# A change to a kernel

A Trainium2 kernel in raw Bass. Each change is traced through the code before it is run; then its result is given, and at the end why.

## The inputs

From the reference program:

~~~python
D_MODEL = 1024
BATCH = 1
SEQ = 256
DEPTH = 1
CTX_LEN = 256
GRID_W = 64
D_CONV = 1024
CONV_W = 3
N_Q_HEADS = 8
N_KV_HEADS = 2
HEAD_DIM = 128
GROUP = N_Q_HEADS // N_KV_HEADS
ROPE_THETA = 10000.0
D_FF = 2816
Q_BLOCK = 128
EPS = 1e-6
N_MOD = 9
Q_W = N_Q_HEADS * HEAD_DIM
KV_W = N_KV_HEADS * HEAD_DIM
PIECE_WIDTHS = (D_CONV, D_CONV, D_CONV, Q_W, KV_W, KV_W, 2 * D_MODEL)
D_IN = int(sum(PIECE_WIDTHS))
SPLITS = tuple(int(s) for s in np.cumsum(PIECE_WIDTHS)[:-1])
DEPTH_2 = 2
CHUNK = 64
A_HEADS = 4
A_WIDTH = D_MODEL
A_HEAD_DIM = A_WIDTH // A_HEADS
CONV_WIDTH = 4
B_HEADS = 8
B_WIDTH = D_MODEL
B_HEAD_DIM = B_WIDTH // B_HEADS
SB_BLOCK = 128
POOL_WINDOWS = (2, 4, 8, 16)
C_GROUPS = len(POOL_WINDOWS)
C_WIDTH = 2 * D_MODEL
C_GROUP_DIM = C_WIDTH // C_GROUPS
N_EVEN = (DEPTH_2 + 1) // 2
N_ODD = DEPTH_2 // 2
EVEN_SPLITS = [A_WIDTH] * 5 + [A_HEADS] * 2 + [B_WIDTH] * 4
EVEN_IN = sum(EVEN_SPLITS)
EVEN_OUT = A_WIDTH + B_WIDTH
ODD_IN = 2 * C_WIDTH
def setup_inputs(seed=0):
    out = dict(first_inputs(seed))
    for name, value in second_inputs(seed + 1).items():
        if name != "x":
            out[name + "_2"] = value
    return out
def setup_inputs(seed=0):
    import zlib
    import numpy as np
    out = dict(_drawn_inputs(seed))
    spreads = {}
    factors = {'q_norm_g': 8.0,
     'k_norm_g': 8.0,
     'post_norm_g_2': 2.909,
     'bias_i_2': 64.0,
     'head_norm_g_2': 4.2}
    for name, (base, spread) in spreads.items():
        noise = np.random.default_rng([zlib.crc32(name.encode()), seed]).standard_normal(out[name].shape)
        drawn = base * np.exp(spread * noise) if base else spread * noise
        out[name] = __import__('jax').numpy.asarray(drawn.astype(out[name].dtype))
    for name, factor in factors.items():
        out[name] = (out[name] * factor).astype(out[name].dtype)
    return out
~~~

## The kernel

This version passes the check below. Parts that the changes do not touch are left out, as marked.

~~~python
from contextlib import ExitStack
import numpy as np
import concourse.bass as bass
from concourse import mybir
F32 = mybir.dt.float32
F32R = mybir.dt.float32r
ALU = mybir.AluOpType
ACT = mybir.ActivationFunctionType
AX = mybir.AxisListType.X
D = 1024
T = 256
DFF = 2816
EPS = 1e-6
NEG = -1e30
WR = 6
SR = 4
LOOK = 3
NS = 6
LANES = 3
LAG = 2
VEC = {}
_at = 0
for _name, _n in (("n1", 8), ("n2", 8), ("n3", 8), ("fin", 8), ("pre0", 8), ("pre1", 8), ("post0", 8),
                  ("post1", 8), ("hn", 8), ("conv", 24), ("bmod", 72), ("cqk", 64), ("psc", 16),
                  ("qg", 1), ("kg", 1), ("c", 16), ("bi", 1), ("bf", 1)):
    VEC[_name] = (_at, _at + _n)
    _at += _n
NVEC = _at
CON = {}
_at = 0
for _name, _n in (("id", 128), ("one", 128), ("perm", 128), ("tri", 128), ("m01", 128), ("nst", 128),
                  ("nca", 128), ("sel", 512), ("cos", 256), ("sin", 256), ("cnt", 26), ("eps", 1),
                  ("hot", 16)):
    CON[_name] = (_at, _at + _n)
    _at += _n
NCON = _at
def constants():
    c = np.zeros((128, NCON), np.float32)
    def put(name, a):
        c[:, CON[name][0]:CON[name][0] + a.shape[1]] = a
# ... lines 41 to 64 left out
    put("cnt", np.tile(np.array(cnt, np.float32)[None, :], (128, 1)))
# ... lines 66 to 71 left out
class Queue:
    def __init__(self, sem):
        self.sem, self.n, self.ops, self.seen = sem, 0, [], {}
    def wait(self, toks):
        for s, v in toks:
            if self.seen.get(id(s), 0) < v:
                self.seen[id(s)] = v
                self.ops.append(lambda e, s=s, v=v: e.wait_ge(s, v))
    def __call__(self, fn, *toks, mark=True):
        self.wait(toks)
        if not mark:
            self.ops.append(fn)
            return None
        self.n += 1
        self.ops.append(lambda e, s=self.sem: fn(e).then_inc(s, 1))
        return (self.sem, self.n)
    def now(self):
        return (self.sem, self.n)
    def play(self, e):
        for op in self.ops:
            op(e)
class Ring:
    def __init__(self, aps, free=()):
        self.aps, self.n, self.free = aps, 0, [list(free) for _ in aps]
    def take(self):
        n = len(self.aps)
        i = next((self.n + j) % n for j in range(n) if self.free[(self.n + j) % n] is not None)
        self.n = i + 1
        free = self.free[i]
        self.free[i] = None
        return i, self.aps[i], free
    def give(self, i, *toks):
        self.free[i] = list(toks)
class Act:
    def __init__(self, h, l):
        self.h, self.l, self.tok = h, l, [[] for _ in range(h.shape[1])]
        self.ctx = [[] for _ in range(h.shape[1])]
def build_program(nc, w, out):
    with ExitStack() as ctx:
        def sem(name):
            return ctx.enter_context(nc.semaphore(name))
        def sbuf(st, name, shape, dt=F32):
            return st.enter_context(nc.sbuf_tensor(name, shape, dt))
# ... lines 115 to 119 left out
        V = sbuf(ctx, "V", [128, NVEC])
        C = sbuf(ctx, "C", [128, NCON])
        X = sbuf(ctx, "X", [128, 8, 512])
        W = sbuf(ctx, "W", [128, WR, 4, 256])
        WH = sbuf(ctx, "WH", [128, SR, 4, 256], F32R)
        WL = sbuf(ctx, "WL", [128, SR, 4, 256], F32R)
        XH = sbuf(ctx, "XH", [128, 8, 512], F32R)
        XL = sbuf(ctx, "XL", [128, 8, 512], F32R)
        TS = sbuf(ctx, "TS", [128, NS, 512])
        SQ = sbuf(ctx, "SQ", [128, 3, 512])
        RS = sbuf(ctx, "RS", [128, 2, 512])
        MOD = sbuf(ctx, "MOD", [128, 72, 2])
        AM = sbuf(ctx, "AM", [128, 3, 2, 8])
        GM = sbuf(ctx, "GM", [128, 2, 2, 8])
        SC = sbuf(ctx, "SC", [128, 16])
        AC0 = sbuf(ctx, "AC0", [128, 4, 256])
        P = ctx.enter_context(nc.psum_tensor("P", [128, 8, 512], F32))
        def vec(name, i=0, n=1):
            return V[:, VEC[name][0] + i:VEC[name][0] + i + n]
        def con(name, a=0, b=None, rows=128):
            s, e = CON[name]
            return C[0:rows, s + a:(e if b is None else s + b)]
        fg = Ring([P[:, i, :] for i in range(4)])
        bg = Ring([P[:, i, :] for i in range(4, 7)])
        ts = Ring([TS[:, i, :] for i in range(NS)])
        sq = Ring([SQ[:, i, :] for i in range(3)])
        rs = Ring([RS[:, i, :] for i in range(2)])
        NB = P[:, 7, :]
        nb_free = [[]]
        def load(i, dst, src, q=act):
            q(lambda e: e.dma_start(dst, src).then_inc(s_in[i], 16), mark=False)
            return (s_in[i], 16)
        t_v = load(0, V[:, :], w["vecs"])
        t_c = load(1, C[:, :], w["consts"])
        t_x, t_cx = (s_in[2], 16), (s_in[3], 16)
        def load_x():
            load(2, X[:, :, 256:512], w["xt"].rearrange("(k p) t -> p k t", p=128), sp)
            load(3, X[:, :, 0:256], w["ctxt"].rearrange("(k p) t -> p k t", p=128), sp)
        class Stream:
            def __init__(self):
                self.specs = []
                self.loaded = self.split = self.used = self.nsplit = 0
                self.wfree = {}
                self.hl = Ring([i for i in range(SR)])
                self.tok = {}
                self.slot = {}
            def pump(self):
                while self.loaded < len(self.specs) and (
                        self.loaded < WR or (self.loaded - WR) in self.wfree):
                    i = self.loaded
                    s = i % WR
                    src, nk, raw = self.specs[i]
                    n = src.shape[2]
                    sp.wait(self.wfree.get(i - WR, []))
                    sp(lambda e, s=s, src=src, nk=nk, n=n: e.dma_start(W[:, s, 0:nk, 0:n], src)
                       .then_inc(s_w[s], 16), mark=False)
                    self.tok[i] = (s_w[s], 16 * (i // WR + 1))
                    if i == WR - 1:
                        load_x()
                    self.loaded += 1
            def prep(self):
                self.pump()
                while (self.split < self.loaded and self.split < self.used + LOOK + 1):
                    i = self.split
                    src, nk, raw = self.specs[i]
                    if raw:
                        self.split += 1
                        continue
                    if all(f is None for f in self.hl.free):
                        break
                    s, _, free = self.hl.take()
                    a = W[:, i % WR, 0:nk, :]
                    h, l = WH[:, s, 0:nk, :], WL[:, s, 0:nk, :]
                    th = act(lambda e, h=h, a=a: e.activation(h, a, ACT.Copy), self.tok[i], *free)
                    tl = dve(lambda e, l=l, a=a, h=h: e.tensor_tensor(l, a, h.bitcast(F32), ALU.subtract),
                             self.tok[i], th, *free)
                    self.wfree[i] = [th, tl]
                    self.slot[i] = (s, h, l, [th, tl])
                    self.split += 1
                    self.pump()
            def take(self):
                self.prep()
                i = self.used
                self.used += 1
                assert i < self.split, "a chunk that isn't ready"
                if self.specs[i][2]:
                    return i, W[:, i % WR, 0:self.specs[i][1], :], None, [self.tok[i]]
                s, h, l, toks = self.slot[i]
                return i, h, l, toks
            def done(self, i, tok):
                if self.specs[i][2]:
                    self.wfree[i] = [tok]
                else:
                    self.hl.give(self.slot[i][0], tok)
                self.prep()
        st = Stream()
        prog = []
        back = []
        turn_at = [0]
        late = []
        def flush():
            while late:
                late.pop(0)()
# ... lines 223 to 233 left out
        def drain():
            while back:
                tick()
        def chunks_of(wt, r0, nk, c0, n=256, raw=False):
            out_ = []
            k = 0
# ... lines 240 to 244 left out
            return out_
        def gemm(wt, r0, nk, c0, xa, cols, evict, transposed=True, x0=0):
            specs = chunks_of(wt, r0, nk, c0)
            a, b = cols
            def run():
                flush()
                x = xa()
                ng = 2 if transposed else (b - a) // 128
                slots = [fg.take() for _ in range(ng)]
                k0 = 0
                for src, m, _ in specs:
                    i, h, l, toks = st.take()
                    pe.wait(toks)
                    for j in range(ng):
                        _, ps, free = slots[j]
                        pe.wait(free)
                        for k in range(m):
                            kk = k0 + k
                            pe.wait(x.tok[x0 + kk])
                            if a == 0:
                                pe.wait(x.ctx[x0 + kk])
                            last = kk == nk - 1
                            if transposed:
                                o = ps[:, 0:b - a]
                                trip = [(h[:, k, j * 128:j * 128 + 128], x.h[:, x0 + kk, a:b]),
                                        (h[:, k, j * 128:j * 128 + 128], x.l[:, x0 + kk, a:b]),
                                        (l[:, k, j * 128:j * 128 + 128], x.h[:, x0 + kk, a:b])]
                            else:
                                o = ps[:, 0:256]
                                ta = a + j * 128
                                trip = [(x.h[:, x0 + kk, ta:ta + 128], h[:, k, :]),
                                        (x.h[:, x0 + kk, ta:ta + 128], l[:, k, :]),
                                        (x.l[:, x0 + kk, ta:ta + 128], h[:, k, :])]
                            for n, (s_, m_) in enumerate(trip):
                                fin = last and n == 2
                                t = pe(lambda e, f=(kk == 0 and n == 0), g=fin, o=o, s_=s_, m_=m_:
                                       e.matmul(o, s_, m_, start=f, stop=g),
                                       mark=fin or (n == 2 and k == m - 1 and j == ng - 1))
                        if last:
                            tok = t
                            give = evict(j, o, tok)
                            fg.give(slots[j][0], *give)
                    st.done(i, pe.now())
                    k0 += m
                    tick()
            prog.append((specs, run))
            more(2 if nk > 8 else 1)
        def call(fn):
            prog.append(([], fn))
        def split(src, x, k, cols, toks, then, scale=None):
            h, l = x.h[:, k, cols[0]:cols[1]], x.l[:, k, cols[0]:cols[1]]
            x.tok[k] = None
            th = act(lambda e: e.activation(h, src, ACT.Copy, scale=1.0 if scale is None else scale), *toks)
            def low():
                if scale is None:
                    tl = dve(lambda e: e.tensor_tensor(l, src, h.bitcast(F32), ALU.subtract), th)
                else:
                    tl = dve(lambda e: e.scalar_tensor_tensor(l, src, scale, h.bitcast(F32), ALU.mult,
                                                              ALU.subtract), th)
                x.tok[k] = [th, tl]
                then([th, tl])
            late.append(low)
        class Stats:
            def __init__(self, n, cols):
                self.n, self.i, self.cols = n, 0, cols
                self.o = NB[:, 0:cols]
                self.late = []
            def add(self, srcs, toks):
                s, q, free = sq.take()
                c = 0
                for src, scale in srcs:
                    d = q[:, c:c + src.shape[1]]
                    c += src.shape[1]
                    t = act(lambda e, d=d, src=src, scale=scale: e.activation(d, src, ACT.Square, scale=scale), *toks, *free)
                self.late.append((s, q[:, 0:self.cols], t))
                if len(self.late) > LAG:
                    self.sum()
            def sum(self):
                s, q, t = self.late.pop(0)
                f, g = self.i == 0, self.i == self.n - 1
                if f:
                    pe.wait(nb_free[0])
                self.t = pe(lambda e, o=self.o: e.matmul(o, con("one"), q, start=f, stop=g), t, t_c)
                sq.give(s, self.t)
                self.i += 1
            def finish(self):
                while self.late:
                    self.sum()
            def rstd(self, dim, src=None, t=None):
                own = src is None
                if own:
                    src, t = self.o, self.t
# ... lines 337 to 343 left out
                return s, r, t3, t2
        def normed(xap, xtok, r, rtok, scale, shift, k, cols, to, *free):
            h, l = XH[:, k, cols[0]:cols[1]], XL[:, k, cols[0]:cols[1]]
            s, tmp, tf = ts.take()
            tmp = tmp[:, 0:xap.shape[1]]
            t1 = dve(lambda e, tmp=tmp: e.scalar_tensor_tensor(tmp, xap, scale, r, ALU.mult, ALU.mult), rtok, *xtok, *tf)
            if shift is None:
                th = act(lambda e, tmp=tmp: e.activation(h, tmp, ACT.Copy), t1, *free)
            else:
                th = act(lambda e, tmp=tmp: e.activation(h, tmp, ACT.Identity, bias=shift), t1, *free)
            def low():
                if shift is None:
                    tl = dve(lambda e: e.tensor_tensor(l, tmp, h.bitcast(F32), ALU.subtract), th, *free)
                else:
                    tl = dve(lambda e: e.scalar_tensor_tensor(l, tmp, shift, h.bitcast(F32), ALU.add,
                                                              ALU.subtract), th, *free)
                to[k] += [th, tl]
                ts.give(s, th, tl)
            late.append(low)
        def trail(n):
            while len(late) > n:
                late.pop(0)()
        tsc = act(lambda e: e.activation(SC[:, :], vec("c", 0, 16), ACT.Silu), t_v)
        mod_tok = {}
        acc_free = [[], []]
        mod_todo = []
        def mod_src(g, k):
            src = w["w_mod"][k * 128:k * 128 + 128, g * 1024:g * 1024 + 1024]
            return [(src.rearrange("p (t c) -> p t c", c=256), 4, True)]
        def mods_first(g):
            specs = [x for k in range(8) for x in mod_src(g, k)]
            def run():
                two = [bg.take() for _ in range(2)]
                pe.wait([tsc, t_c] + two[0][2] + two[1][2])
                for k in range(8):
                    i, a, _, toks = st.take()
                    pe.wait(toks)
                    for n in range(2):
                        t = pe(lambda e, a=a, k=k, n=n: e.matmul(two[n][1][0:2, :], SC[:, 2 * k:2 * k + 2],
                                                                 a[:, 2 * n:2 * n + 2, :], start=k == 0, stop=k == 7),
                               mark=n == 1)
                    st.done(i, t)
                rows = [ts.take() for _ in range(2)]
                tc = []
                for n in range(2):
                    tc.append(dve(lambda e, n=n: e.tensor_copy(rows[n][1][0:2, :], two[n][1][0:2, :]), t, *rows[n][2]))
                ps = two[0][1]
                for j in range(8):
                    t = pe(lambda e, j=j: e.matmul(ps[:, 2 * j:2 * j + 2],
                                              rows[j // 4][1][0:2, (j % 4) * 128:(j % 4) * 128 + 128],
                                              con("id", 0, 2, 2), start=True, stop=True), *tc)
                for n in range(2):
                    ts.give(rows[n][0], t)
                mod_out(g, ps, (0, 1), t)
                for n in range(2):
                    bg.give(two[n][0], mod_tok[g])
            prog.append((specs, run))
        def mod_out(g, ps, vs, t):
            for v in vs:
                t = dve(lambda e, v=v: e.tensor_tensor(
                    MOD[:, 8 * g:8 * g + 8, v], ps[:, v:v + 15:2], vec("bmod", 8 * g, 8), ALU.add), t, t_v)
            mod_tok[g] = t
        def mod_part(g, k, vs):
            specs = mod_src(g, k)
            def run():
                if k == 0:
                    while mod_todo:
                        tick()
                i, a, _, toks = st.take()
                for v in vs:
                    acc = ACC[v]()
                    c = SC[:, 2 * k + v:2 * k + v + 1]
                    if k == 0:
                        t = dve(lambda e, acc=acc, c=c: e.tensor_scalar(acc, a, c, None, ALU.mult), *toks, tsc, *acc_free[v])
                    else:
                        t = dve(lambda e, acc=acc, c=c: e.scalar_tensor_tensor(acc, a, c, acc, ALU.mult, ALU.add), *toks,
                                acc_free[v])
                    acc_free[v] = t if k < 7 else [t]
                st.done(i, t)
                if k == 7:
                    mod_todo.append(g)
                    back.insert(0, mod_sum(g, vs))
# ... lines 426 to 441 left out
        def mod_list(gs):
            for g in gs:
                for k in range(8):
                    mod_plan.append((g, k, (0, 1) if g < 5 else (0,)))
        def more(n):
            for _ in range(n):
                if mod_plan:
                    mod_part(*mod_plan.pop(0))
        def need(*gs):
            for g in gs:
                while g not in mod_tok:
                    tick()
        def mod(i, k, v):
            return MOD[:, 8 * i + k, v:v + 1]
        def scales(n, name, i):
            for v in range(2 if n < 2 else 1):
                t = dve(lambda e, v=v: e.scalar_tensor_tensor(
                    AM[:, n, v, :], MOD[:, 8 * i:8 * i + 8, v], 1.0, vec(name, 0, 8), ALU.add, ALU.mult),
                    mod_tok[i])
            am_tok[n] = t
        am_tok = {}
        gm_tok = {}
        def gates(n, i):
            for v in range(2 - n):
                t = dve(lambda e, v=v: e.tensor_scalar(
                    GM[:, n, v, :], MOD[:, 8 * i:8 * i + 8, v], 0.5, None, ALU.mult), mod_tok[i])
            gm_tok[n] = t
        hx = Act(XH, XL)
        xs = {}
        x_tok = [[t_x, t_cx] for _ in range(8)]
        pe_mark = {"hx": []}
        def norm_mod(n, i, both):
            def run():
                a = 0 if both else 256
                stt = xs.pop("st", None)
                if stt is None:
                    stt = Stats(8, 512 - a)
                    for k in range(8):
                        stt.add([(X[:, k, a:512], 1.0)], x_tok[k])
                stt.finish()
                free = pe_mark["hx"]
                s, r, f = rs.take()
                t = act(lambda e: e.activation(r[:, a:512], NB[:, 0:512 - a], ACT.Sqrt, scale=1.0 / D,
                                               bias=con("eps")), stt.t, t_c, *f)
                nb_free[0] = [t]
                halves = ((0, (256, 512), hx.tok), (1, (0, 256), hx.ctx))[:2 if both else 1]
                rt = [dve(lambda e, c=c: e.reciprocal(r[:, c[0]:c[1]], r[:, c[0]:c[1]]), t)
                      for _, c, _ in (halves if n == 0 else halves[:1])]
                for k in range(8):
                    hx.tok[k], hx.ctx[k] = [], []
                def one(k, v, c, to, tr):
                    normed(X[:, k, c[0]:c[1]], x_tok[k], r[:, c[0]:c[1]], tr, AM[:, n, v, k:k + 1],
                           mod(i, k, v), k, c, to, am_tok[n], mod_tok[i], *free)
                    trail(2)
                if n == 0:
                    for k in range(8):
                        for (v, c, to), tr in zip(halves, rt):
                            one(k, v, c, to, tr)
                else:
                    for v, c, to in halves:
                        if v == 1:
                            rt = [dve(lambda e, c=c: e.reciprocal(r[:, c[0]:c[1]], r[:, c[0]:c[1]]), t)]
                        for k in range(8):
                            one(k, v, c, to, rt[0])
                flush()
                rs.give(s, *hx.tok[7], *hx.ctx[7])
            return run
        def ffn(win, wout, n, both, hid, square):
# ... lines 510 to 541 left out
            for f0, f1 in ((0, 12), (12, 22)):
                def mark():
                    hid_free[0] = [pe.now()]
                call(mark)
# ... lines 546 to 552 left out
            def end():
                pe_mark["hx"] = [pe.now()]
            call(end)
        def square_of(a):
            def square(k):
                if k == 0:
                    xs["st"] = Stats(8, 512 - a)
                xs["st"].add([(X[:, k, a:512], 1.0)], x_tok[k])
            return square
        def square_twice(k):
            if k == 0:
                xs["st"] = Stats(8, 512)
            xs["st"].add([(X[:, k, 256:512], 1.0), (X[:, k, 256:512], vec("fin", k))], x_tok[k])
        ACC = [lambda: AC0[:, :, :], lambda: ph["acc"][:, :, :]]
        now = lambda: [q.now() for q in (pe, act, dve) if q.n]
        mods_first(0)
        call(lambda: [square_of(0)(k) for k in range(8)])
        mods_first(1)
        call(lambda: scales(0, "n1", 1))
        call(norm_mod(0, 0, True))
        ph = {}
        def open_ffn(tag, n):
            def run():
                s = ExitStack()
                ph["st"] = s
                h = sbuf(s, f"GH{tag}", [128, 12, n], F32R)
                l = sbuf(s, f"GL{tag}", [128, 12, n], F32R)
                ph["hid"] = Act(h, l)
                if n == 512:
                    ph["acc"] = sbuf(s, "AC1", [128, 4, 256])
            return run
        def close():
            ph["st"].close()
        call(open_ffn(1, 512))
        mod_list([2, 3, 4, 5])
# ... lines 588 to 613 left out
        def ev_copy(dst, key, base=0):
            def evict(j, ps, tok):
                t = act(lambda e: e.activation(m[dst][:, base + j, 0:ps.shape[1]], ps, ACT.Copy), tok, *m["f"])
                m[key][base + j] = t
                return [t]
            return evict
        WIN = w["w_in"]
# ... lines 621 to 715 left out
            def missing(i):
                h = i // 2
                return not (("q", h) in m["ready"] and ("k", h // 4, 0) in m["ready"]
                            and ("k", h // 4, T) in m["ready"])
# ... lines 720 to 744 left out
        def start_attention():
            back.append(attention())
# ... lines 747 to 819 left out
        def open_ga():
            gk["f"] = now()
# ... lines 822 to 834 left out
        def reuse():
            m["f"] = [pe.now()]
            m["o2"] = Act(m["y"].h, m["y"].l)
# ... lines 838 to 840 left out
        def marks():
            pe_mark["hx"] = [pe.now()]
# ... lines 843 to 886 left out
        def norm_plain(gain):
            def run():
                stt = xs.pop("st")
                stt.finish()
                s, r, t, _ = stt.rstd(D)
                for k in range(8):
                    hx.tok[k] = []
                    normed(X[:, k, 256:512], x_tok[k], r, t, vec(gain, k), None, k, (256, 512), hx.tok,
                           *pe_mark["hx"])
                    trail(2)
                flush()
                rs.give(s, *hx.tok[7])
# ... lines 899 to 901 left out
        WAB = w["w_in_ab_2"]
        def open_even():
# ... lines 904 to 920 left out
            e["br"] = Ring([X[:, 2 * i:2 * i + 2, 0:256] for i in range(4)], f)
            t = dve(lambda en: en.memset(e["cv"][:, :, :], 0.0), *f)
            e["cr"] = Ring([e["cv"][:, i, :] for i in range(3)], [t])
            e["gz"] = dve(lambda en: en.memset(e["g"][:, :, :], 0.0), *f)
        call(open_even)
        def gate_rows():
            specs = []
            for c in range(2):
                src = WAB[c * 512:c * 512 + 512, 5120:5248].rearrange("(t p) c -> p t c", p=128)
                specs.append((src, 4, True))
            def run():
                fi, ps, free = bg.take()
                fi2, ps2, free2 = bg.take()
                pe.wait(free + free2)
                for c in range(2):
                    i, a, _, toks = st.take()
                    pe.wait(toks)
                    for k in range(4):
                        kk = 4 * c + k
                        pe.wait(hx.tok[kk])
                        for hf, src in ((0, XH), (1, XL)):
                            f, g = kk == 0 and hf == 0, kk == 7 and hf == 1
                            xx = src[:, kk, 256:512].bitcast(F32)
                            pe(lambda en, xx=xx, a=a, f=f, g=g, k=k: en.matmul(
                                ps[0:4, 0:T], a[:, k, 0:4], xx, start=f, stop=g), mark=False)
                            t = pe(lambda en, xx=xx, a=a, f=f, g=g, k=k: en.matmul(
                                ps2[0:4, 0:T], a[:, k, 4:8], xx, start=f, stop=g), mark=True)
                    st.done(i, t)
                back.append(gate_chain(fi, ps, fi2, ps2, t))
            prog.append((specs, run))
        def gate_chain(fi, ps, fi2, ps2, t):
                G = e["g"]
                ig, lf, t2 = G[:, 0, 128:384], G[:, 1, 128:384], G[:, 2, 128:384]
                bi = V[0:4, VEC["bi"][0]:VEC["bi"][1]]
                bf = V[0:4, VEC["bf"][0]:VEC["bf"][1]]
                ti = dve(lambda en, ps=ps: en.tensor_scalar(ig, ps[0:4, 0:T], bi, None, ALU.add), t, e["gz"])
                tf = dve(lambda en: en.tensor_scalar(lf, ps2[0:4, 0:T], bf, None, ALU.add), t, e["gz"])
                bg.give(fi, ti)
                bg.give(fi2, tf)
                ta = act(lambda en: en.activation(t2, lf, ACT.Abs), tf)
                ta = act(lambda en: en.activation(t2, t2, ACT.Exp, scale=-1.0), ta)
                ta = act(lambda en: en.activation(t2, t2, ACT.Ln, bias=1.0), ta)
                tb = dve(lambda en: en.scalar_tensor_tensor(lf, lf, 0.0, t2, ALU.min, ALU.subtract), ta)
                cur = 1
                def doubling(cur, nxt, op, t):
                    for s in (1, 2, 4, 8, 16, 32, 64, 128):
                        t = dve(lambda en, a=cur, b=nxt, s=s: en.tensor_tensor(
                            G[:, b, 128:384], G[:, a, 128:384], G[:, a, 128 - s:384 - s], op), t)
                        cur, nxt = nxt, cur
                    return cur, t
                cur, tb = doubling(1, 3, ALU.add, tb)
                tz = dve(lambda en: en.tensor_tensor(t2, ig, G[:, 1, 128:384], ALU.subtract), tb, ti)
                e["arow"] = tz
                tc = dve(lambda en: en.tensor_copy(G[:, 4, 128:384], t2), tz)
                cur, tc = doubling(4, 3, ALU.max, tc)
                tn = dve(lambda en: en.tensor_scalar(G[:, 4, 128:384], G[:, 4, 128:384], 0.0, -1.0, ALU.max, ALU.mult),
                         tc)
                tm = dve(lambda en: en.tensor_tensor(G[:, 5, 128:384], G[:, 4, 128:384], G[:, 1, 128:384],
                                                     ALU.subtract), tn)
                e["rows"] = tm
                yield
                yield
                yield
                yield
                yield
                fi, ps, free = bg.take()
                for j in range(2):
                    t = pe(lambda en, ps=ps, j=j: en.transpose(ps[:, 4 * j:4 * j + 4], G[:, 2, 128 + 128 * j:256 + 128 * j],
                                                        con("id", 0, 4, 4)), tz, *free)
                t = dve(lambda en, ps=ps: en.tensor_copy(e["at"][:, :, :], ps[:, 0:8].rearrange("p (j h) -> p j h", j=2)), t)
                bg.give(fi, t)
                e["att"] = t
        gate_rows()
        def ev_conv(name, h):
            def evict(j, ps, tok):
                if j == 0:
                    e[name, h] = [*e["buf"][name].take(), []]
                _, b, free, toks = e[name, h]
                ch = (0 if name == "q" else 8) + 2 * h + j
                ci, u, cf = e["cr"].take()
                t0 = act(lambda en: en.activation(u[:, 3:T + 3], ps, ACT.Copy), tok, *cf)
                si, y, sf = ts.take()
                y = y[:, 0:T]
                t = dve(lambda en, y=y: en.tensor_scalar(y, u[:, 0:T], vec("cqk", ch), None, ALU.mult), t0, *sf)
                for c in (1, 2, 3):
                    t = dve(lambda en, y=y, c=c: en.scalar_tensor_tensor(y, u[:, c:c + T], vec("cqk", 16 * c + ch), y,
                                                                    ALU.mult, ALU.add), t)
                e["cr"].give(ci, t)
                o = b[:, j, :]
                ta = act(lambda en, y=y: en.activation(o, y, ACT.Tanh, scale=0.5), t, *free)
                t = dve(lambda en, y=y: en.scalar_tensor_tensor(o, o, 1.0, y, ALU.add, ALU.mult), ta)
                ts.give(si, t)
                toks.append(t)
                return [t0]
            return evict
        def ev_plain(name, h, func=ACT.Copy, scale=1.0):
            def evict(j, ps, tok):
                if j == 0:
# ... lines 1019 to 1035 left out
        def mlstm(h):
# ... lines 1037 to 1041 left out
            G = e["g"]
# ... lines 1043 to 1077 left out
            b4, p4, f4 = bg.take()
            pe.wait(f4 + vt)
            for j in range(2):
                o = p4[:, j * T:j * T + T]
# ... lines 1082 to 1192 left out
        LAT = (256, 512)
# ... lines 1194 to 1234 left out
        def open_post():
            pe_mark["hx"] = [pe.now()]
            e["kf"] = now()
            e["yb"] = X[:, :, 0:256]
# ... lines 1239 to 1261 left out
        WC = w["w_in_c_2"]
        def ev_pool(g, base):
            def evict(j, ps, tok):
                k = base + j
                wdw = 2 << g
                ci, cv, cf = o["cr"].take()
                ta = act(lambda en: en.activation(cv[:, 0, 16:16 + T], ps, ACT.Copy), tok, *cf)
                cur, nxt, t, s = 0, 1, ta, 1
                while s < wdw:
                    t = dve(lambda en, a=cur, b=nxt, s=s: en.tensor_tensor(
                        cv[:, b, 16:16 + T], cv[:, a, 16:16 + T], cv[:, a, 16 - s:16 + T - s], ALU.add), t)
                    cur, nxt = nxt, (2 if nxt == 1 else 1)
                    s *= 2
                si, y, sf = ts.take()
                y = y[:, 0:T]
                off = (0, 1, 4, 11)[g]
                n = wdw - 1
                t1 = dve(lambda en, y=y, cur=cur: en.tensor_tensor(y[:, 0:n], cv[:, cur, 16:16 + n], con("cnt", off, off + n),
                                                     ALU.mult), t, *sf)
                t2 = dve(lambda en, y=y, cur=cur: en.tensor_scalar(y[:, n:T], cv[:, cur, 16 + n:16 + T], 1.0 / wdw, None, ALU.mult),
                         t, *sf)
                t = dve(lambda en, y=y: en.tensor_tensor(y, y, cv[:, 0, 16:16 + T], ALU.subtract), t1, t2)
                o["cr"].give(ci, t)
                p = o["p"][g % 2]
                split(y, p, k, (0, T), [t, *o["pf"][g % 2]], lambda tk: ts.give(si, *tk))
                return [ta]
            return evict
        def ev_z(base):
            def evict(j, ps, tok):
                k = base + j
                t = act(lambda en: en.activation(o["z"][:, k, :], ps, ACT.Silu), tok, *o["zf"][k])
                o["zt"][k] = t
                return [t]
            return evict
        def ev_mix(g, base):
            def evict(j, ps, tok):
                k = base + j
                c = 4 * g + k
                si, y, sf = ts.take()
                y = y[:, 0:T]
                t = dve(lambda en, y=y: en.scalar_tensor_tensor(y, ps, vec("psc", c), o["z"][:, k, :], ALU.mult, ALU.mult),
                        tok, o["zt"][k], *sf)
                o["zf"][k] = [t]
                split(y, o["y"], c, (0, T), [t, *o["f"]], lambda tk: ts.give(si, *tk))
                return [t]
            return evict
        def odd_p(g):
            for i in range(2):
                gemm(WC, 0, 8, 512 * g + 256 * i, lambda: hx, LAT, ev_pool(g, 2 * i))
        odd_p(0)
        for g in range(4):
            for i in range(2):
                gemm(WC, 0, 8, 2048 + 512 * g + 256 * i, lambda: hx, LAT, ev_z(2 * i))
            if g < 3:
                odd_p(g + 1)
            for i in range(2):
                gemm(w["pool_w_2"][g], 0, 4, 256 * i, lambda g=g: o["p"][g % 2], (0, T), ev_mix(g, 2 * i))
            def pm(g=g):
                o["pf"][g % 2] = [pe.now()]
            call(pm)
        def open_post2():
            e["kf"] = now()
        call(open_post2)
        ev, end = post("post1", "yb")
        for i in range(4):
            gemm(w["w_out_c_2"], 0, 16, 256 * i, lambda: o["y"], (0, T), ev(2 * i))
        call(end)
        call(close)
        def store():
            for k in range(8):
                sp(lambda en, k=k: en.dma_start(out[k * 128:k * 128 + 128, :], X[:, k, 256:512]).then_inc(s_out, 16),
                   *x_tok[k], mark=False)
            sp.wait([(s_out, 16 * 8)])
        call(store)
        for specs, _ in prog:
            st.specs += specs
        for _, run in prog:
            run()
        block = ctx.enter_context(nc.Block())
        @block.sync
        def _(en):
            sp.play(en)
        @block.scalar
        def _(en):
            act.play(en)
        @block.vector
        def _(en):
            dve.play(en)
        @block.tensor
        def _(en):
            pe.play(en)
WEIGHTS = ["w_mod", "ffn1_w_in", "ffn1_w_out", "w_in", "w_branch_conv", "w_branch_attn", "w_out", "ffn2_w_in",
           "ffn2_w_out", "w_in_ab_2", "w_out_ab_2", "w_in_c_2", "pool_w_2", "w_out_c_2"]
def vectors(a):
    v = np.zeros((128, NVEC), np.float32)
    def put(name, x):
        s, e = VEC[name]
        v[:, s:e] = np.asarray(x).reshape(e - s, 128).T
    put("n1", a["norm1_g"])
    put("n2", a["norm2_g"])
    put("n3", a["norm3_g"])
# ... lines 1363 to 1380 left out
def kernel(**inputs):
# ... lines 1382 to 1392 left out
    aps = {n: nc.dram_tensor(f"in_{n}", a.shape, mybir.dt.from_np(a.dtype), kind="ExternalInput").ap()
           for n, a in arrays.items()}
    out = nc.dram_tensor("out_x", (D, T), F32, kind="ExternalOutput").ap()
# ... lines 1396 to 1399 left out
~~~

## The check

Each version is built for the chip and then run in the instruction-level simulator with its race detector on. The run must end, and the outputs must be finite and agree with the reference within bounds. A version can fail by a data race, a semaphore race, a deadlock, NaN or inf, wrong values, a read of memory that it has not written, or a refusal by the build. The simulator fills memory that was never written with NaN and refuses most reads of bytes that still belong to an earlier tile.

## Change 1, to the kernel above

~~~diff
--- before.py
+++ after.py
@@ -17,7 +17,6 @@
 LOOK = 3
 NS = 6
 LANES = 3
-LAG = 2
 VEC = {}
 _at = 0
 for _name, _n in (("n1", 8), ("n2", 8), ("n3", 8), ("fin", 8), ("pre0", 8), ("pre1", 8), ("post0", 8),
@@ -174,7 +173,7 @@
                     sp(lambda e, s=s, src=src, nk=nk, n=n: e.dma_start(W[:, s, 0:nk, 0:n], src)
                        .then_inc(s_w[s], 16), mark=False)
                     self.tok[i] = (s_w[s], 16 * (i // WR + 1))
-                    if i == WR - 1:
+                    if i == 3:
                         load_x()
                     self.loaded += 1
             def prep(self):
@@ -188,8 +187,9 @@
                     if all(f is None for f in self.hl.free):
                         break
                     s, _, free = self.hl.take()
-                    a = W[:, i % WR, 0:nk, :]
-                    h, l = WH[:, s, 0:nk, :], WL[:, s, 0:nk, :]
+                    n = src.shape[2]
+                    a = W[:, i % WR, 0:nk, 0:n]
+                    h, l = WH[:, s, 0:nk, 0:n], WL[:, s, 0:nk, 0:n]
                     th = act(lambda e, h=h, a=a: e.activation(h, a, ACT.Copy), self.tok[i], *free)
                     tl = dve(lambda e, l=l, a=a, h=h: e.tensor_tensor(l, a, h.bitcast(F32), ALU.subtract),
                              self.tok[i], th, *free)
@@ -305,8 +305,9 @@
                 then([th, tl])
             late.append(low)
         class Stats:
-            def __init__(self, n, cols):
+            def __init__(self, n, cols, lag=1):
                 self.n, self.i, self.cols = n, 0, cols
+                self.lag, self.m, self.acc = lag, 0, None
                 self.o = NB[:, 0:cols]
                 self.late = []
             def add(self, srcs, toks):
@@ -316,8 +317,23 @@
                     d = q[:, c:c + src.shape[1]]
                     c += src.shape[1]
                     t = act(lambda e, d=d, src=src, scale=scale: e.activation(d, src, ACT.Square, scale=scale), *toks, *free)
-                self.late.append((s, q[:, 0:self.cols], t))
-                if len(self.late) > LAG:
+                q = q[:, 0:self.cols]
+                self.m += 1
+                if self.lag == 1 and self.n == 8:
+                    if self.m == 1:
+                        self.acc = (s, q, t)
+                        return
+                    if self.m < 7:
+                        s0, q0, t0 = self.acc
+                        t = pool(lambda e, q=q: e.tensor_tensor(q0, q0, q, ALU.add), t0, t)
+                        sq.give(s, t)
+                        self.acc = (s0, q0, t)
+                        return
+                    if self.m == 7:
+                        self.late.append(self.acc)
+                        self.n = 3
+                self.late.append((s, q, t))
+                while len(self.late) > self.lag:
                     self.sum()
             def sum(self):
                 s, q, t = self.late.pop(0)
@@ -370,34 +386,62 @@
         def mod_src(g, k):
             src = w["w_mod"][k * 128:k * 128 + 128, g * 1024:g * 1024 + 1024]
             return [(src.rearrange("p (t c) -> p t c", c=256), 4, True)]
-        def mods_first(g):
-            specs = [x for k in range(8) for x in mod_src(g, k)]
-            def run():
-                two = [bg.take() for _ in range(2)]
-                pe.wait([tsc, t_c] + two[0][2] + two[1][2])
+        def mods_first():
+            for c in range(4):
+                specs = []
+                for g in (1, 0):
+                    for r in (0, 512):
+                        src = w["w_mod"][r:r + 512, g * 1024 + c * 256:g * 1024 + c * 256 + 256]
+                        specs.append((src.rearrange("(t p) c -> p t c", p=128), 4, True))
+                def run(c=c):
+                    for g in (1, 0):
+                        bi, ps, bf = bg.take()
+                        pe.wait([tsc] + bf)
+                        for b in range(2):
+                            i, a, _, toks = st.take()
+                            pe.wait(toks)
+                            for k in range(4):
+                                kk = 4 * b + k
+                                for j in range(2):
+                                    o = ps[:, 2 * j:2 * j + 2]
+                                    t = pe(lambda e, o=o, a=a, k=k, kk=kk, j=j: e.matmul(
+                                        o, a[:, k, j * 128:j * 128 + 128], SC[:, 2 * kk:2 * kk + 2],
+                                        start=kk + j == 0, stop=kk + j == 8), mark=k == 3 and j == 1)
+                            st.done(i, t)
+                        for v in range(2):
+                            td = dve(lambda e, ps=ps, v=v, g=g: e.tensor_tensor(
+                                MOD[:, 8 * g + 2 * c:8 * g + 2 * c + 2, v], ps[:, v:v + 3:2],
+                                vec("bmod", 8 * g + 2 * c, 2), ALU.add), t, t_v)
+                            tg = td
+                            if g == 1:
+                                td = dve(lambda e, v=v: e.scalar_tensor_tensor(
+                                    AM[:, 0, v, 2 * c:2 * c + 2], MOD[:, 8 + 2 * c:10 + 2 * c, v], 1.0,
+                                    vec("n1", 2 * c, 2), ALU.add, ALU.mult), td)
+                        bg.give(bi, tg)
+                    mod_tok[0] = mod_tok[1] = am_tok[0] = td
+                    first_norm(c)
+                prog.append((specs, run))
+        def first_norm(c):
+            if c == 0:
+                stt = Stats(8, 512, 2)
                 for k in range(8):
-                    i, a, _, toks = st.take()
-                    pe.wait(toks)
-                    for n in range(2):
-                        t = pe(lambda e, a=a, k=k, n=n: e.matmul(two[n][1][0:2, :], SC[:, 2 * k:2 * k + 2],
-                                                                 a[:, 2 * n:2 * n + 2, :], start=k == 0, stop=k == 7),
-                               mark=n == 1)
-                    st.done(i, t)
-                rows = [ts.take() for _ in range(2)]
-                tc = []
-                for n in range(2):
-                    tc.append(dve(lambda e, n=n: e.tensor_copy(rows[n][1][0:2, :], two[n][1][0:2, :]), t, *rows[n][2]))
-                ps = two[0][1]
-                for j in range(8):
-                    t = pe(lambda e, j=j: e.matmul(ps[:, 2 * j:2 * j + 2],
-                                              rows[j // 4][1][0:2, (j % 4) * 128:(j % 4) * 128 + 128],
-                                              con("id", 0, 2, 2), start=True, stop=True), *tc)
-                for n in range(2):
-                    ts.give(rows[n][0], t)
-                mod_out(g, ps, (0, 1), t)
-                for n in range(2):
-                    bg.give(two[n][0], mod_tok[g])
-            prog.append((specs, run))
+                    stt.add([(X[:, k, :], 1.0)], x_tok[k])
+                stt.finish()
+                s, r, free = rs.take()
+                t = act(lambda e, r=r: e.activation(r, NB, ACT.Sqrt, scale=1.0 / D, bias=con("eps")), stt.t, t_c, *free)
+                nb_free[0] = [t]
+                rt = [dve(lambda e, a=a, r=r: e.reciprocal(r[:, a:a + 256], r[:, a:a + 256]), t) for a in (256, 0)]
+                xs["r"] = (s, r, rt)
+            s, r, rt = xs["r"]
+            for k in (2 * c, 2 * c + 1):
+                hx.tok[k], hx.ctx[k] = [], []
+                for v, (a, b), to in ((0, (256, 512), hx.tok), (1, (0, 256), hx.ctx)):
+                    normed(X[:, k, a:b], [*x_tok[k], am_tok[0]], r[:, a:b], rt[v], AM[:, 0, v, k:k + 1],
+                           mod(0, k, v), k, (a, b), to, am_tok[0])
+                    trail(2)
+            flush()
+            if c == 3:
+                rs.give(s, *hx.tok[7], *hx.ctx[7])
         def mod_out(g, ps, vs, t):
             for v in vs:
                 t = dve(lambda e, v=v: e.tensor_tensor(
@@ -565,11 +609,7 @@
             xs["st"].add([(X[:, k, 256:512], 1.0), (X[:, k, 256:512], vec("fin", k))], x_tok[k])
         ACC = [lambda: AC0[:, :, :], lambda: ph["acc"][:, :, :]]
         now = lambda: [q.now() for q in (pe, act, dve) if q.n]
-        mods_first(0)
-        call(lambda: [square_of(0)(k) for k in range(8)])
-        mods_first(1)
-        call(lambda: scales(0, "n1", 1))
-        call(norm_mod(0, 0, True))
+        mods_first()
         ph = {}
         def open_ffn(tag, n):
             def run():
@@ -927,62 +967,62 @@
             specs = []
             for c in range(2):
                 src = WAB[c * 512:c * 512 + 512, 5120:5248].rearrange("(t p) c -> p t c", p=128)
-                specs.append((src, 4, True))
+                specs.append((src, 4, False))
             def run():
                 fi, ps, free = bg.take()
-                fi2, ps2, free2 = bg.take()
-                pe.wait(free + free2)
+                pe.wait(free)
+                o = ps[0:8, 0:T]
                 for c in range(2):
-                    i, a, _, toks = st.take()
+                    i, h, l, toks = st.take()
                     pe.wait(toks)
                     for k in range(4):
                         kk = 4 * c + k
                         pe.wait(hx.tok[kk])
-                        for hf, src in ((0, XH), (1, XL)):
-                            f, g = kk == 0 and hf == 0, kk == 7 and hf == 1
-                            xx = src[:, kk, 256:512].bitcast(F32)
-                            pe(lambda en, xx=xx, a=a, f=f, g=g, k=k: en.matmul(
-                                ps[0:4, 0:T], a[:, k, 0:4], xx, start=f, stop=g), mark=False)
-                            t = pe(lambda en, xx=xx, a=a, f=f, g=g, k=k: en.matmul(
-                                ps2[0:4, 0:T], a[:, k, 4:8], xx, start=f, stop=g), mark=True)
+                        for n, (u, x) in enumerate(((h, XH), (h, XL), (l, XH))):
+                            t = pe(lambda en, u=u, x=x, k=k, kk=kk, n=n: en.matmul(o, u[:, k, 0:8], x[:, kk, 256:512],
+                                                        start=kk == 0 and n == 0, stop=kk == 7 and n == 2),
+                                   mark=k == 3 and n == 2)
                     st.done(i, t)
-                back.append(gate_chain(fi, ps, fi2, ps2, t))
+                back.append(gate_chain(fi, ps, t))
             prog.append((specs, run))
-        def gate_chain(fi, ps, fi2, ps2, t):
+        def gate_chain(fi, ps, t):
                 G = e["g"]
                 ig, lf, t2 = G[:, 0, 128:384], G[:, 1, 128:384], G[:, 2, 128:384]
                 bi = V[0:4, VEC["bi"][0]:VEC["bi"][1]]
                 bf = V[0:4, VEC["bf"][0]:VEC["bf"][1]]
+                si, tmp, sf = ts.take()
+                tmp = tmp[0:8, 0:T]
+                tt = dve(lambda en, tmp=tmp, ps=ps: en.tensor_copy(tmp, ps[0:8, 0:T]), t, *sf)
                 ti = dve(lambda en, ps=ps: en.tensor_scalar(ig, ps[0:4, 0:T], bi, None, ALU.add), t, e["gz"])
-                tf = dve(lambda en: en.tensor_scalar(lf, ps2[0:4, 0:T], bf, None, ALU.add), t, e["gz"])
-                bg.give(fi, ti)
-                bg.give(fi2, tf)
+                yield
+                tp = pe(lambda en, tmp=tmp, ps=ps: en.matmul(ps[0:4, T:2 * T], con("id", 4, 8, 8), tmp, start=True, stop=True), tt)
+                ts.give(si, tp)
+                tf = dve(lambda en, ps=ps: en.tensor_scalar(lf, ps[0:4, T:2 * T], bf, None, ALU.add), tp, e["gz"])
+                bg.give(fi, ti, tf)
                 ta = act(lambda en: en.activation(t2, lf, ACT.Abs), tf)
                 ta = act(lambda en: en.activation(t2, t2, ACT.Exp, scale=-1.0), ta)
                 ta = act(lambda en: en.activation(t2, t2, ACT.Ln, bias=1.0), ta)
+                yield
                 tb = dve(lambda en: en.scalar_tensor_tensor(lf, lf, 0.0, t2, ALU.min, ALU.subtract), ta)
-                cur = 1
                 def doubling(cur, nxt, op, t):
                     for s in (1, 2, 4, 8, 16, 32, 64, 128):
+                        if s in (4, 32):
+                            yield
                         t = dve(lambda en, a=cur, b=nxt, s=s: en.tensor_tensor(
                             G[:, b, 128:384], G[:, a, 128:384], G[:, a, 128 - s:384 - s], op), t)
                         cur, nxt = nxt, cur
-                    return cur, t
-                cur, tb = doubling(1, 3, ALU.add, tb)
+                    return t
+                tb = yield from doubling(1, 3, ALU.add, tb)
                 tz = dve(lambda en: en.tensor_tensor(t2, ig, G[:, 1, 128:384], ALU.subtract), tb, ti)
                 e["arow"] = tz
                 tc = dve(lambda en: en.tensor_copy(G[:, 4, 128:384], t2), tz)
-                cur, tc = doubling(4, 3, ALU.max, tc)
+                yield
+                tc = yield from doubling(4, 3, ALU.max, tc)
                 tn = dve(lambda en: en.tensor_scalar(G[:, 4, 128:384], G[:, 4, 128:384], 0.0, -1.0, ALU.max, ALU.mult),
                          tc)
                 tm = dve(lambda en: en.tensor_tensor(G[:, 5, 128:384], G[:, 4, 128:384], G[:, 1, 128:384],
                                                      ALU.subtract), tn)
                 e["rows"] = tm
-                yield
-                yield
-                yield
-                yield
-                yield
                 fi, ps, free = bg.take()
                 for j in range(2):
                     t = pe(lambda en, ps=ps, j=j: en.transpose(ps[:, 4 * j:4 * j + 4], G[:, 2, 128 + 128 * j:256 + 128 * j],
@@ -1001,8 +1041,8 @@
                 t0 = act(lambda en: en.activation(u[:, 3:T + 3], ps, ACT.Copy), tok, *cf)
                 si, y, sf = ts.take()
                 y = y[:, 0:T]
-                t = dve(lambda en, y=y: en.tensor_scalar(y, u[:, 0:T], vec("cqk", ch), None, ALU.mult), t0, *sf)
-                for c in (1, 2, 3):
+                t0 = t = act(lambda en, y=y: en.activation(y, ps, ACT.Copy, scale=vec("cqk", 48 + ch)), tok, *sf)
+                for c in (0, 1, 2):
                     t = dve(lambda en, y=y, c=c: en.scalar_tensor_tensor(y, u[:, c:c + T], vec("cqk", 16 * c + ch), y,
                                                                     ALU.mult, ALU.add), t)
                 e["cr"].give(ci, t)
@@ -1278,9 +1318,10 @@
                 n = wdw - 1
                 t1 = dve(lambda en, y=y, cur=cur: en.tensor_tensor(y[:, 0:n], cv[:, cur, 16:16 + n], con("cnt", off, off + n),
                                                      ALU.mult), t, *sf)
-                t2 = dve(lambda en, y=y, cur=cur: en.tensor_scalar(y[:, n:T], cv[:, cur, 16 + n:16 + T], 1.0 / wdw, None, ALU.mult),
+                t2 = dve(lambda en, y=y, cur=cur: en.scalar_tensor_tensor(y[:, n:T], cv[:, cur, 16 + n:16 + T], 1.0 / wdw,
+                                                            cv[:, 0, 16 + n:16 + T], ALU.mult, ALU.subtract),
                          t, *sf)
-                t = dve(lambda en, y=y: en.tensor_tensor(y, y, cv[:, 0, 16:16 + T], ALU.subtract), t1, t2)
+                t = dve(lambda en, y=y: en.tensor_tensor(y[:, 0:n], y[:, 0:n], cv[:, 0, 16:16 + n], ALU.subtract), t1, t2)
                 o["cr"].give(ci, t)
                 p = o["p"][g % 2]
                 split(y, p, k, (0, T), [t, *o["pf"][g % 2]], lambda tk: ts.give(si, *tk))
@@ -1305,15 +1346,15 @@
                 split(y, o["y"], c, (0, T), [t, *o["f"]], lambda tk: ts.give(si, *tk))
                 return [t]
             return evict
-        def odd_p(g):
-            for i in range(2):
-                gemm(WC, 0, 8, 512 * g + 256 * i, lambda: hx, LAT, ev_pool(g, 2 * i))
-        odd_p(0)
+        def odd_p(g, i):
+            gemm(WC, 0, 8, 512 * g + 256 * i, lambda: hx, LAT, ev_pool(g, 2 * i))
+        for i in range(2):
+            odd_p(0, i)
         for g in range(4):
             for i in range(2):
                 gemm(WC, 0, 8, 2048 + 512 * g + 256 * i, lambda: hx, LAT, ev_z(2 * i))
-            if g < 3:
-                odd_p(g + 1)
+                if g < 3:
+                    odd_p(g + 1, i)
             for i in range(2):
                 gemm(w["pool_w_2"][g], 0, 4, 256 * i, lambda g=g: o["p"][g % 2], (0, T), ev_mix(g, 2 * i))
             def pm(g=g):
@@ -1344,6 +1385,9 @@
         @block.scalar
         def _(en):
             act.play(en)
+        @block.gpsimd
+        def _(en):
+            pool.play(en)
         @block.vector
         def _(en):
             dve.play(en)
~~~

### Trace

1. Hunks in order.
 - `LAG` goes.
 - X loads move after weight chunk 3.
 - `prep` slices W, WH and WL to the chunk's own width.
 - `Stats` gains `lag` and sums squares on `pool` in SQ.
 - `mods_first` writes MOD and AM from one bg bank per (c, g), and `first_norm` follows it.
 - The five start-up calls become one.
 - `gate_rows` uses one bg bank of 8 rows with split weights. `gate_chain` moves rows 4..7 by a PE matmul and yields at other points.
 - `ev_conv` does tap 3 on ACT.
 - `ev_pool` fuses a subtraction.
 - The odd gemms are reordered.
 - A gpsimd block plays `pool`.

2. Is the SP order still live? `if i == 3: load_x()` puts the X loads after W slots 0..3, none of which waits. Chunks 4 and 5 follow. X consumers wait on `s_in[2]` and `s_in[3]` at 16. This closes.

3. Widths: for the 128-column gate chunk, `W[:, i % WR, 0:nk, 0:n]` reads exactly what the DMA wrote. For 256 columns nothing changes. `done` returns the `hl` slot with a marked PE token.

4. Stats with n=8 and lag 1.
 - m=1 keeps its slot as `acc`. For m=2..6 a free slot is taken, pool does `q0 = q0 + q` waiting on `t0, t`, and the slot is given with the pool token.
 - The chain on q0 waits on pool's own semaphore, which the Trainium skill's GPSIMD page requires between dependent Pool instructions.
 - At m=7 `acc` enters `late`, n becomes 3, and matmul i=0 has start. m=8 sums i=1, and `finish` sums i=2 with stop. At most two SQ slots are held.
 - The operands are fp32 in SBUF, so GpSimd may take them.
 - With lag 2, two squares are held when the third is taken, and eight matmuls run.
 - The definition of `pool` lies among lines left out, so it cannot be checked.

5. `mods_first`, c=0, g=1.
 - Chunks of rows 0..511 and 512..1023 arrive in spec order. Sixteen matmuls write columns 0:2 and 2:4.
 - Does `start=kk + j == 0` leave j=1 without a start? The first matmul clears the whole bank's bits in all four quadrants, so (kk=0, j=1) overwrites and kk=1..7 add. The PSUM page of the Trainium skill states this idiom for disjoint columns. Stop falls at kk=7, j=1, and that page gives `last_mm` no effect.
 - `ps[:, v:v + 3:2]` picks v and v+2, matching MOD rows 8g+2c and 8g+2c+1. For c=3, g=1 those are 14 and 15.
 - AM needs MOD of g=1, and the second DVE operation waits on `td`. The bank is given with the last reader `tg`.

6. `first_norm` and the removed waits.
 - Removing `scales` and `norm_mod` removes the AM and MOD waits. `normed` now gets `am_tok[0]` in both xtok and `*free`, so DVE and the ACT bias read wait.
 - `rt[0]` covers 256..511 and `rt[1]` covers 0..255, matching v.
 - Every c ends with `flush()`. r is given at c=3 after the tokens of k=7.
 - TS holds at most three slots here. NB is bank 7, apart from bg banks 4..6.

7. `gate_rows`: `o = ps[0:8, 0:T]` collects h·XH, h·XL and l·XH over kk=0..7. Start is at kk=0, n=0; stop is at kk=7, n=2. Rows 0..3 are input gates and 4..7 forget gates. `con("id", 4, 8, 8)` is 8 by 4 and selects rows 4..7. The values are right.

8. `gate_chain` in PSUM. Is every reader of the bank finished before PE writes it again?
 - DVE issues `tt`, a copy of `ps[0:8, 0:T]`, with token n. It then issues `ti`, which reads `ps[0:4, 0:T]`, with token n+1.
 - After the yield, PE issues `ps[0:4, T:2 * T]`, waiting only on `tt`.
 - T is 256, so columns 0..255 and 256..511 are the two halves of one 2 KiB bank, and both accesses lie in quadrant 0. The bytes differ, the bank does not.

9. Could another PE wait cover n+1? Let the last gate chunk be G.
 - Its `done` splits G+1..G+4 before the chain is appended, filling all four `hl` slots.
 - Chunk G+1's `done` splits G+5. If the following tick advances this chain, `tt` and `ti` come after that split.
 - Chunk G+2 waits only on its old split tokens. Its tick may then issue the matmul.
 - G+6 is the first split queued behind `ti`, and PE uses it four chunks later.
 - The first fg slot given by `ev_conv` carries an ACT token that does not depend on `ti`.
 - `tick` is left out, so its exact spacing is unseen. No printed line makes the matmul wait for `ti`.

10. What does that allow? When DVE finishes `tt` it may begin `ti` just as PE is released. The Trainium skill says a TensorE write and a VectorE read in one bank and quadrant collide even at disjoint columns, and that a semaphore must guard the bank. `bg.give(fi, ti, tf)` guards only the next tenant. The former code put the forget gates in a separate `ps2`.

11. Rest of `gate_chain`: eight steps of `doubling` return the result to its first index (1 or 4). Each step waits on the one before, and the `ps` lambdas bind defaults. There are now seven yields before `e["att"]`, against five. Whether `mlstm` ticks until ready is in lines left out, so nothing is concluded.

12. `ev_conv`: `48 + ch` reaches 63 of 64 columns. ACT writes u and then y; the later token covers both under ACT's strict FIFO. DVE adds taps 0..2. `return [t0]` is the second ACT token, so both PSUM reads are covered.

13. `ev_pool`: the tail is finished by the fused operation, the head by the subtraction on `0:n` waiting on `t1, t2`. For g=3, n=15. The odd order writes `p[(g+1) % 2]` while `p[g % 2]` waits for its mix; `pm(g-1)` set `pf` earlier. No conflict.

14. Weighing: start-up, statistics, convolution and pooling close on their tokens. What remains is the forget-gate matmul entering a bank that `ti` may still be reading, with no edge between them. Whether another PE wait covers `ti` depends on the unseen tick spacing, so the fault is possible rather than certain. The forecast is a PSUM bank race, with moderate confidence.

Verdict before the run: it fails with a data race (chance of passing: 42 in 100).

### Result

The version failed with a data race.

~~~text
PsumBankConflict: PSUM bank conflict (core 0): PE WRITE(P) and the earlier DVE READ(P) both use PSUM bank 6, partitions 0-31, and nothing orders them: the earlier instruction is DVE instruction #798 and engine PE is only synchronized with DVE instructions through #797.
Prior Instruction I-5328 : DVE TensorScalarPtr wait:S[s_dve]>=793 out=[dt.float32@G_set+128:[[2304, 4], [1, 256]]] in=[dt.float32@P_set+3072:[[4096, 4], [1, 256]], dt.float32@V_set+266:[[268, 4], [1, 1]]] op0=AluOpType.add reverse0=False op1=AluOpType.bypass reverse1=False apply_transpose=False is_tensor_scalar_addr=False is_scalar_tensor_tensor=False is_tensor_tensor_scan=False negate_second_output=False  update:S[s_dve]++1
Current Instruction I-12754 :  PE Matmult wait:S[s_dve]>=797 out=[dt.float32@P_set+3328:[[4096, 4], [1, 256]]] in=[dt.float32@TS_set+2560:[[3072, 8], [1, 256]], dt.float32@C_set+4:[[1963, 8], [1, 4]]] start_tensor_calc=True stop_tensor_calc=True tile_size=(32, 32) tile_position=(0, 0)  update:S[s_pe]++1
~~~

## Trying a fix

Step 8 found this fault: DVE #798 is `ti`, reading bank 6 at 3072, while `tp` writes from 3328 after waiting only for 797, `tt`. The repair puts `ti` before `tp`; `tp` is the place, since it already waits on DVE. Other printed bank hand-overs carry their last reader.

~~~diff
--- before.py
+++ after.py
@@ -996,5 +996,5 @@
                 ti = dve(lambda en, ps=ps: en.tensor_scalar(ig, ps[0:4, 0:T], bi, None, ALU.add), t, e["gz"])
                 yield
-                tp = pe(lambda en, tmp=tmp, ps=ps: en.matmul(ps[0:4, T:2 * T], con("id", 4, 8, 8), tmp, start=True, stop=True), tt)
+                tp = pe(lambda en, tmp=tmp, ps=ps: en.matmul(ps[0:4, T:2 * T], con("id", 4, 8, 8), tmp, start=True, stop=True), tt, ti)
                 ts.give(si, tp)
                 tf = dve(lambda en, ps=ps: en.tensor_scalar(lf, ps[0:4, T:2 * T], bf, None, ALU.add), tp, e["gz"])
~~~

With `ti` among its tokens, `tp` waits for DVE 798, so both reads of bank 6 end before the write. `ti` needs only the earlier gate matmuls and `e["gz"]`, so the wait adds no cycle, and no space is taken. What remains is a fault hidden behind this one: the moved yields meet left-out consumers in `mlstm`, and the pool code rests on a left-out definition. A pass is likely. Chance of passing: 85 in 100.

The patched version passed the check.

The pass confirms that PE's write ordered after `ti` clears the message, and that no further fault shows in the simulator; the patched version was not run on a chip. The patch cures the fault with one wait. It gives up only the possible overlap of `tp` with `ti`; the single bank and the PE move of the forget gates stay. The left-out consumers that the forecast names raised no fault.

## Why change 1 failed

The deciding rule is in the Trainium skill's PSUM page: a bank is guarded by bank and quadrant, not by address, so two engines that use disjoint halves of one bank in the same quadrant still need an order. The kernel before the change put the forget gates in a separate `ps2`, and both groups of matmuls preceded `t`, so no PE write followed `ti` inside the bank's tenancy.

On a chip (not run) an actual overlap raises `PSUM_COLLISION` and can corrupt the read; whether timing makes them overlap is not shown.

The trace in hindsight. The forecast was right, by the true cause. Steps 8 and 10 decided it. Step 9 asked whether another PE wait already covered `ti` and found none in the printed lines; it leaned on the tick spacing, which is left out, and the message settles that doubt. One detail of step 9 is off: `take` of G has already run `prep` up to G+3, so the `done` of G adds only the split of G+4; the conclusion that no split behind `ti` reaches PE in time does not change. Recounted: sixteen matmuls per group and column block, rows 14 and 15, seven yields against five, column 63 of 64, n=15.

One sentence of step 4 overstates its rule: the GPSIMD page asks for a wait between two Pool instructions where the second reads partitions that a different core wrote, not between all dependent ones. Here every operand spans the same 128 partitions, so each core reads what it wrote itself. Step 4's open point about `pool` and step 11's about `mlstm` ticks rested on left-out lines; the patched version passes with both unchanged, in the simulator only.

To carry over. When a change makes one engine access a second region of a PSUM bank and quadrant that another engine may still be using, check that the access is ordered, by its own waits or through others, after every earlier access of that other engine there, not only after the one that produced its operand.
